# A change to a kernel

A Trainium2 kernel in raw Bass. Each change is traced through the code before it is run; then its result is given, and at the end why.

## The inputs

From the reference program:

~~~python
D_MODEL = 1024
BATCH = 1
SEQ = 1024
DEPTH = 1
N_META = 16
WINDOW = 128
BLOCK = 128
PREFIX = BLOCK
PAD_FRONT = PREFIX - N_META
ATT_HEADS = 8
ATT_KV_HEADS = 2
ATT_HEAD_DIM = 64
ATT_GROUP = ATT_HEADS // ATT_KV_HEADS
ATT_Q = ATT_HEADS * ATT_HEAD_DIM
ATT_KV = ATT_KV_HEADS * ATT_HEAD_DIM
DN_HEADS = 4
DN_HEAD_DIM = 128
DN_W = DN_HEADS * DN_HEAD_DIM
DN_CHUNK = 64
CONV_WIDTH = 4
D_FF = -(-8 * D_MODEL // (3 * 256)) * 256
RMS_EPS = 1e-6
IN_SIZES = (ATT_Q, ATT_KV, ATT_KV, DN_W, DN_W, DN_W, DN_W, DN_HEADS, DN_HEADS, D_MODEL, D_MODEL)
IN_WIDTH = ATT_Q + 2 * ATT_KV + 4 * DN_W + 2 * DN_HEADS + 2 * D_MODEL
kernel_name = "hybrid_swa_sink_gated_deltanet_parallel"
_drawn_inputs = setup_inputs
def setup_inputs(seed: int = 0) -> dict:
    key = jax.random.key(seed)
    ks = jax.random.split(key, 20)
    f32 = jnp.float32
    nrm = lambda k, shape, scale: jax.random.normal(k, shape, f32) * scale
    gain = lambda k, shape: 1.0 + 0.02 * jax.random.normal(k, shape, f32)
    dt = jnp.exp(jax.random.uniform(ks[5], (DEPTH, DN_HEADS), f32, jnp.log(1e-3), jnp.log(1e-1)))
    return {
        "x": nrm(ks[0], (BATCH, SEQ, D_MODEL), 1.0),
        "meta_tokens": nrm(ks[1], (N_META, D_MODEL), 1.0),
        "w_in": nrm(ks[2], (DEPTH, D_MODEL, IN_WIDTH), D_MODEL ** -0.5),
        "b_in": nrm(ks[3], (DEPTH, IN_WIDTH), 0.02),
        "conv_w": nrm(ks[4], (DEPTH, CONV_WIDTH, 3 * DN_W), CONV_WIDTH ** -0.5),
        "a_log": jnp.log(jax.random.uniform(ks[6], (DEPTH, DN_HEADS), f32, 1.0, 16.0)),
        "dt_bias": dt + jnp.log(-jnp.expm1(-dt)),
        "dn_norm_w": gain(ks[7], (DEPTH, DN_HEAD_DIM)),
        "att_sinks": nrm(ks[8], (DEPTH, ATT_HEADS), 1.0),
        "w_att_out": nrm(ks[9], (DEPTH, ATT_Q, D_MODEL), ATT_Q ** -0.5),
        "w_dn_out": nrm(ks[10], (DEPTH, DN_W, D_MODEL), DN_W ** -0.5),
        "w_out": nrm(ks[11], (DEPTH, D_MODEL, D_MODEL), D_MODEL ** -0.5),
        "norm_mix_pre": gain(ks[12], (DEPTH, D_MODEL)),
        "norm_mix_post": gain(ks[13], (DEPTH, D_MODEL)),
        "norm_ffn_pre": gain(ks[14], (DEPTH, D_MODEL)),
        "norm_ffn_post": gain(ks[15], (DEPTH, D_MODEL)),
        "w_ffn_in": nrm(ks[16], (DEPTH, D_MODEL, 2 * D_FF), D_MODEL ** -0.5),
        "w_ffn_out": nrm(ks[17], (DEPTH, D_FF, D_MODEL), D_FF ** -0.5),
    }
def setup_inputs(seed=0):
    import zlib
    import numpy as np
    out = dict(_drawn_inputs(seed))
    spreads = {}
    factors = {'dn_norm_w': 3.496,
     'att_sinks': 8.0,
     'norm_mix_post': 3.344,
     'norm_ffn_pre': 3.471,
     'norm_ffn_post': 4.973}
    for name, (base, spread) in spreads.items():
        noise = np.random.default_rng([zlib.crc32(name.encode()), seed]).standard_normal(out[name].shape)
        drawn = base * np.exp(spread * noise) if base else spread * noise
        out[name] = __import__('jax').numpy.asarray(drawn.astype(out[name].dtype))
    for name, factor in factors.items():
        out[name] = (out[name] * factor).astype(out[name].dtype)
    return out
~~~

## The kernel

This version passes the check below. Parts that the changes do not touch are left out, as marked.

~~~python
import concourse.bass as bass
from concourse import mybir
import numpy as np
F32 = mybir.dt.float32
F32R = mybir.dt.float32r
ACT = mybir.ActivationFunctionType
ALU = mybir.AluOpType
AX = mybir.AxisListType
P = 128
D = 1024
KT = D // P
TOK = 1024
NT = TOK // P
META = 16
LW = META + TOK
HALF = 512
THIRD = 352
LAST = LW - 2 * THIRD
FF = 2816
EPS = 1e-6
NEG = -1.0e30
DH = 4
HD = 64
# ... lines 24 to 29 stand in the diff
DELTA_OPS = [("KS", 0), ("P1", 1), ("DnT", 2), ("D2", 0), ("D2T", 1), ("VN", 2), ("D4", 0), ("D4T", 1), ("M2", 2),
             ("dS", 0), ("D8", 1), ("P2", 2), ("M3", 0), ("M4", 1), ("B", 2), ("BT", 0), ("gam", 1),
             ("B2", 2), ("B2T", 0), ("Ninv", 1), ("W2", 2), ("oT", 0), ("KK", 1), ("B4", 2), ("KQ", 0),
             ("W3", 2), ("vT", 0), ("TT", 2), ("kT", 0)]
SCAN = ["KS", "VN", "P1", "dS", "P2", "oT"]
FRONT = ["gam", "KK", "KQ", "vT", "kT"]
META_OPS = ["gam", "KK", "vT", "kT", "DnT", "D2", "D2T", "D4", "D4T", "M2", "D8", "M3", "M4", "VN", "dS"]
ATT_OPS = ["S00", "S01", "O0", "S10", "S11", "O1"]
def lane_of(op):
    return dict(DELTA_OPS)[op]
def ops_in(step, lane):
    every = [o for o, l in DELTA_OPS if l == lane]
    front = [o for o in every if o in FRONT]
    scan = [o for o in every if o in SCAN]
# ... lines 44 to 50 stand in the diff
    lane = lane_of(op)
    if isinstance(c, int):
        order = [o for step in range(NT + 2) for o in ops_in(step, lane)]
        return order.index((op, c)) + 1
    step = c + (op in SCAN) - (op in FRONT)
    every = [o for o, l in DELTA_OPS if l == lane]
    done = len(ops_in(0, lane)) + len(ops_in(1, lane))
    return (step - 2) * len(every) + (done + every.index(op) + 1)
def att_filled(op, c):
    return (c - 1) * len(ATT_OPS) + (ATT_OPS.index(op) + 2)
def build(nc, x, meta, w_in, b_in, conv_w, a_log, dt_bias, dn_norm_w, att_sinks, w_att, w_dn, w_out,
          n_pre, n_post, f_pre, f_post, w_fi, w_fo, out):
    qkv_d = nc.dram_tensor("qkv_scratch", [12, P, LW], F32, kind="Internal").ap()
    gate_d = nc.dram_tensor("gate_scratch", [16, P, TOK], F32, kind="Internal").ap()
    x2_d = nc.dram_tensor("x2_scratch", [8, P, TOK], F32, kind="Internal").ap()
# ... lines 66 to 76 left out
        def take(name, shape, dt=F32):
            n = 4 * int(np.prod(shape[1:]))
            t = at(name, shape, dt, cur[0])
            cur[0] += (n + 31) // 32 * 32
            assert cur[0] <= start + size, (name, cur[0] - start, size)
            return t
# ... lines 83 to 94 left out
    params = keep("params", [P, P])
# ... lines 96 to 108 left out
    small = keep("small", [P, 96])
# ... lines 110 to 117 left out
    take = region(R0, R1 - R0)
    h_hi = take("h_hi", [P, KT, LW], F32R)
    h_lo = take("h_lo", [P, KT, LW], F32R)
    take = region(R1, R2 - R1)
# ... lines 122 to 133 left out
    take = region(R2, R3 - R2)
# ... lines 135 to 138 left out
    take = region(R3, end - R3)
    xsq = take("x_square", [P, 2, D])
    take = region(R2 - 4 * NT * D, 4 * NT * D)
    xin = take("x_in", [P, NT, D])
    take = region(R2, R3 - R2)
    rawc = take("conv_in", [P, 2, 3 + LW])
    cv = take("conv_sum", [P, 2, LW])
    cs = take("stored", [P, 2, LW])
    take = region(R3, end - R3)
    sqc = take("qk_squares", [P, 2, LW])
# ... lines 149 to 155 stand in the diff
                 B4="X5", D4T="X6", M1="X7", M3="X7", W1="X7", W3="X7", M2="X8", M4="X8", W2="X8")
# ... lines 157 to 163 stand in the diff
    take = region(R0, R1 - R0)
    y_hi = take("y_hi", [P, KT, TOK], F32R)
    y_lo = take("y_lo", [P, KT, TOK], F32R)
    take = region(R1, R2 - R1)
    m_hi = take("m_hi", [P, KT, TOK], F32R)
    m_lo = take("m_lo", [P, KT, TOK], F32R)
    take = region(R2, R3 - R2)
    gin = take("gates_in", [P, 2, 2, TOK])
    mt = take("merge_parts", [P, 2, TOK])
    take = region(R2, R3 - R2)
    oT = take("o_T", [P, KT, TOK])
    take = region(R3, end - R3)
    sqt = take("square", [P, 2, TOK])
    rb = take("rms_bc", [P, TOK])
    acc = at("square_sum", [P, TOK], F32, R0 + 4 * KT * TOK)
    take = region(R0, R1 - R0)
    xtok = take("x_tokens", [P, NT, D])
    take = region(R1, R2 - R1)
    f_hi = take("f_hi", [P, KT, TOK], F32R)
    f_lo = take("f_lo", [P, KT, TOK], F32R)
    take = region(R0, R1 - R0)
    u_hi = take("u_hi", [P, KT, TOK], F32R)
    u_lo = take("u_lo", [P, KT, TOK], F32R)
    take = region(R2, R3 - R2)
    facc = take("ffn_sum", [P, KT, TOK])
    take = region(R3, end - R3)
    sg = take("silu_gate", [P, TOK])
    up = take("hidden", [P, TOK])
    take = region(R1, R2 - R1)
    x2b = take("x2_back", [P, KT, TOK])
# ... lines 194 to 196 left out
    def sem(name):
        return nc.alloc_semaphore(name)
    raw_in = [sem("raw_in0"), sem("raw_in1")]
    w_hi, w_lo = sem("w_hi"), sem("w_lo")
    mm_done = sem("mm_done")
    evac = [sem("evac0"), sem("evac1")]
    x_in = [sem("x_in0"), sem("x_in1")]
    x_sum, x_rs, x_nrm, x_tr, x_wt, x_hi, x_lo = (sem("x_sum"), sem("x_rs"), sem("x_nrm"), sem("x_tr"), sem("x_wt"),
                                                  sem("x_hi"), sem("x_lo"))
    par_in, par_tr, par_ok, wd_in, wd_h, wd_l = (sem("par_in"), sem("par_tr"), sem("par_ok"), sem("wd_in"),
                                                 sem("wd_h"), sem("wd_l"))
    consts, bc_in = sem("consts"), sem("bc_in")
    conv_in, conv_ok, silu_ok = sem("conv_in"), sem("conv_ok"), sem("silu_ok")
    dz_ok, gz_ok = sem("dz_ok"), sem("gz_ok")
    stored = [sem("stored0"), sem("stored1")]
    dab_cp, dab_tr = sem("dab_cp"), sem("dab_tr")
    dab_mm, dab_add, dab_act, dab_g, cum_mm, cols_ok = (sem("dab_mm"), sem("dab_add"), sem("dab_act"), sem("dab_g"),
                                                        sem("cum_mm"), sem("cols_ok"))
    full = [sem("lane0_full"), sem("lane1_full"), sem("lane2_full")]
    free = [sem("lane0_read"), sem("lane1_read"), sem("lane2_read")]
    s_full, s_free, p_full, p_free = sem("score_full"), sem("score_read"), sem("probT_full"), sem("probT_read")
    qkv_in = [sem("qkv_in0"), sem("qkv_in1")]
    qk_sq, qk_sum, norm_ok, col_ok = sem("qk_sq"), sem("qk_sum"), sem("norm_ok"), sem("col_ok")
    sq_ok, rr_ok, a1_ok, a2_ok, dt_ok, dl_ok, dlb_ok, de_ok, m1_ok, w1_ok, dn_ok = (
        sem("sq_ok"), sem("rr_ok"), sem("a1_ok"), sem("a2_ok"), sem("dt_ok"), sem("dl_ok"), sem("dlb_ok"),
        sem("de_ok"), sem("m1_ok"), sem("w1_ok"), sem("dn_ok"))
    o_ok, osq_ok, ored_ok, of_ok, on_ok = sem("o_ok"), sem("osq_ok"), sem("ored_ok"), sem("of_ok"), sem("on_ok")
    win_ok, sc_ok, nm_ok, ex_ok, rec_ok, pr_ok = (sem("win_ok"), sem("sc_ok"), sem("nm_ok"), sem("ex_ok"),
                                                  sem("rec_ok"), sem("pr_ok"))
    pcopy = sem("pcopy")
    y_h, y_l, gate_in = sem("y_h"), sem("y_l"), [sem("gate_in0"), sem("gate_in1")]
    mrg, m_h, m_l = sem("mrg"), sem("m_h"), sem("m_l")
    o_sq, o_sum, xt_in = sem("o_sq"), sem("o_sum"), sem("xt_in")
    n_mm, n_add, n_pow, n_dg, n_bc, n_rb = (sem("n_mm"), sem("n_add"), sem("n_pow"), sem("n_dg"), sem("n_bc"),
                                            sem("n_rb"))
    xt_ps, x2_ok, x2_st, fw, f_h, f_l = (sem("xt_ps"), sem("x2_ok"), sem("x2_st"), sem("fw"), sem("f_h"),
                                         sem("f_l"))
# ... lines 234 to 241 stand in the diff
        if isinstance(value, int) and value <= 0:
            return
        eng.wait_ge(s, value)
    def settle(eng):
        eng.wait_ge(consts, 1)
    def steps(eng, first, last, body, peel=0):
        for n in range(first, first + peel):
            body(n, n // 2, n % 2)
        s = first + peel
        if s == last:
            return
        assert (last - s) % 2 == 0
        if last - s == 2:
            for n in (s, s + 1):
                body(n, n // 2, n % 2)
            return
        with eng.Fori(0, (last - s) // 2) as i:
            for u in (0, 1):
                body(i * 2 + (s + u), i + (s + u) // 2, (s + u) % 2)
# ... lines 261 to 267 left out
    def banks(b, n=2):
        return ps[:, b:b + n, :].rearrange("p a b -> p (a b)")
    def split_hi(n1, m1, u1):
        wait(nc.scalar, raw_in[u1], (m1 + 1) * 48)
        wait(nc.scalar, mm_done, n1 - 1)
        nc.scalar.activation(whi[:, u1], raw[:, u1], ACT.Copy).then_inc(w_hi, 1)
    def split_lo(n1, m1, u1):
        wait(nc.vector, w_hi, n1 + 1)
        nc.vector.tensor_tensor(wlo[:, u1], raw[:, u1], whi[:, u1].bitcast(F32), ALU.subtract).then_inc(w_lo, 1)
    def after(n, m, u):
        return (n + 1, m + u, 1 - u)
    def dense(n, m, u, hi, lo, c0, nk=KT, meta_cols=False, ks=None, bank=0, arrive=None):
        if ks is None:
            wait(nc.tensor, w_lo, n + 1)
            wait(nc.tensor, evac[u], m)
            ks = list(range(nk))
        groups = [(4 * u + bank + b, c0 + b * HALF, HALF) for b in range(2)]
        if meta_cols:
            groups = [(4 * u + b, b * THIRD, (THIRD, THIRD, LAST)[b]) for b in range(3)]
        def chunk(k, b, c, w):
            for i, (a, mv) in enumerate(((whi, hi), (whi, lo), (wlo, hi))):
                last = MM(ps[:, b, 0:w], a[:, u, k, :], mv[:, k, c:c + w],
                          start=(k == ks[0] and i == 0), stop=(k == ks[-1] and i == 2))
            return last
        if arrive:
            for k in ks:
                arrive(k)
                for b, c, w in groups:
                    last = chunk(k, b, c, w)
        else:
            for b, c, w in groups:
                for k in ks:
                    last = chunk(k, b, c, w)
        return last
# ... lines 302 to 304 left out
    def _(sp):
# ... lines 306 to 310 left out
        for dst, cnt, src in ((GRP, 18, b_in[K0:DAB0]), (R_BG, 16, b_in[G0:G0 + 2048]), (R_PRE, 8, n_pre),
                              (R_POST, 8, n_post), (R_FPRE, 8, f_pre), (R_FPOST, 8, f_post), (R_DNW, 1, dn_norm_w),
                              (R_CONV, 48, conv_w.rearrange("k c -> (k c)"))):
            sp.dma_start(prow[dst:dst + cnt, :], src.rearrange("(t p) -> t p", p=P)).then_inc(par_in, 16)
        def load(n, m, u, pieces):
            wait(sp, w_lo, n - 1)
            for dst, src in pieces:
                sp.dma_start(dst, src).then_inc(raw_in[u], 48 // len(pieces))
# ... lines 319 to 322 left out
        def q_w2(n, m, u):
            j = n - N_Q
            wait(sp, w_lo, n - 1)
# ... lines 326 to 333 left out
        def merge_w(n, m, u):
            wait(sp, w_lo, n - 1)
            c = (n - N_MERGE) * P
            for g in range(2):
                src = w_att[g * GRP * HD:(g + 1) * GRP * HD, bass.ds(c, P)].rearrange("(j p) c -> p j c", p=HD)
                sp.dma_start(raw[g * HD:(g + 1) * HD, u, 0:4, :], src).then_inc(raw_in[u], 16)
# ... lines 340 to 350 left out
        for dst, src in ((dab_b, b_in[DAB0:DAB0 + 8]), (dtb, dt_bias), (alog, a_log), (sink, att_sinks)):
            sp.dma_start(dst[:], src.rearrange("(a c) -> a c", a=1).to_broadcast([P, src.shape[0]])).then_inc(bc_in, 16)
# ... lines 353 to 380 left out
        steps(sp, N_G + 2, N_MERGE, g_step)
        g_step(N_MERGE, N_MERGE // 2, 0)
        g_step(N_MERGE + 1, N_MERGE // 2, 1)
        sp.wait_ge(mm_done, N_MERGE)
# ... lines 385 to 387 left out
        def chunk_load(c, m, u):
            if isinstance(c, int) and c == 2:
                sp.wait_ge(full[lane_of("dS")], filled("dS", 0))
            elif not (isinstance(c, int) and c == 1):
                wait(sp, full[lane_of("P1")], filled("P1", c - 2))
            sp.dma_start(qkv[:, u], qkv_d[:, :, bass.ds((c - 1) * P + META, P)].rearrange("t p c -> p t c")
                         ).then_inc(qkv_in[u], 16)
# ... lines 395 to 402 stand in the diff
            for g in range(2):
                sp.dma_start(gin[:, u, g, :], gate_d[bass.ds(j + 8 * g, 1)].rearrange("a p c -> p (a c)")
                             ).then_inc(gate_in[u], 16)
        gates_load(N_MERGE, N_MERGE // 2, 0)
        gates_load(N_MERGE + 1, N_MERGE // 2, 1)
# ... lines 408 to 410 left out
        steps(sp, N_MERGE + 2, N_OUT, merge_step)
        out_w(N_OUT, N_OUT // 2, 0)
        out_w(N_OUT + 1, N_OUT // 2, 1)
        sp.wait_ge(mm_done, N_OUT)
        sp.dma_start(xtok[:], x.rearrange("(t p) d -> p t d", p=P)).then_inc(xt_in, 16)
        steps(sp, N_OUT + 2, N_FF, out_w)
# ... lines 417 to 425 left out
        n0 = N_FF
        for gi, sz in enumerate(FF_GROUPS):
            in_w, out_w2 = ffn_weights(n0, sum(FF_GROUPS[:gi]), sz)
            if gi == 0:
# ... lines 430 to 432 left out
                sp.dma_start(x2_d.rearrange("t p c -> p t c"), oT[:]).then_inc(x2_st, 16)
# ... lines 434 to 439 left out
        sp.wait_ge(mm_done, n0 - KT)
        sp.dma_start(x2b[:], x2_d.rearrange("t p c -> p t c")).then_inc(x2_back, 16)
# ... lines 442 to 447 left out
    def _(pool):
# ... lines 449 to 542 left out
        def lower(c, L=P):
            pool.wait_ge(dn_ok, c + 1)
            g.tensor_tensor(buf["En"][0:L, :, 0:L], buf["t1"][0:L, :, 0:L], buf["Dn"][0:L, :, 0:L],
                            ALU.subtract).then_inc(de_ok, 1)
        def plus_one(dst, src, c, signal, L=P):
            pool.wait_ge(free[lane_of(src)], filled(src, c))
            g.tensor_tensor(buf[dst][0:L, :, 0:L], buf[src][0:L, :, 0:L],
                            ident[0:L, 0:L].unsqueeze(1).to_broadcast([L, DH, L]), ALU.add).then_inc(signal, 1)
        def out_norm(c, u):
# ... lines 552 to 560 left out
            g.tensor_tensor(buf["on"][:], buf["op"][:], OF.unsqueeze(2).to_broadcast([P, DH, P]),
                            ALU.mult).then_inc(on_ok, 1)
        def windows(c, u, first=False):
            if not first:
                pool.wait_ge(s_full, att_filled("O1", c - 2))
# ... lines 566 to 568 left out
        def probs(c, i):
            pool.wait_ge(rec_ok, (c - 1) * 4 + (i + 1))
            pb = prob[:, i % 2]
            g.tensor_tensor(pb, pb, small[:, 56 + 2 * (i % 2):58 + 2 * (i % 2)].unsqueeze(2)
                            .to_broadcast([P, 2, META + 2 * P]), ALU.mult).then_inc(pr_ok, 1)
# ... lines 574 to 596 left out
        pool.wait_ge(s_free, 1)
# ... lines 598 to 602 left out
        def merge_add(n, m, u):
            pool.wait_ge(evac[u], m + 1)
            wait(pool, m_l, n - N_MERGE)
            g.tensor_tensor(mt[:, 0, :], mt[:, 0, :], mt[:, 1, :], ALU.add).then_inc(mrg, 1)
        steps(pool, N_MERGE, N_OUT, merge_add, peel=2)
        def sum_squares(base, acc):
            pool.wait_ge(o_sq, base + 2)
            g.tensor_tensor(acc[:], sqt[:, 0, :], sqt[:, 1, :], ALU.add).then_inc(o_sum, 2)
            for k in range(2, KT - 1):
                g.drain()
                pool.wait_ge(o_sq, base + k + 1)
                g.tensor_tensor(acc[:], acc[:], sqt[:, k % 2, :], ALU.add).then_inc(o_sum, 1)
        sum_squares(0, acc)
        sum_squares(KT, acc)
        n0 = N_FF
        done = 0
        for sz in FF_GROUPS:
            def hidden_lo(j, m, u, done=done, n0=n0):
                pool.wait_ge(u_h, j + (done + 1))
                g.tensor_tensor(u_lo[:, bass.ds(j, 1), :].rearrange("p a c -> p (a c)"), up[:],
                                u_hi[:, bass.ds(j, 1), :].rearrange("p a c -> p (a c)").bitcast(F32),
                                ALU.subtract).then_inc(u_l, 1)
            steps(pool, 0, sz, hidden_lo)
# ... lines 626 to 631 stand in the diff
        def x_square(t, m, u):
            act.wait_ge(x_in[u], (m + 1) * 16)
            if not (isinstance(t, int) and t < 2):
                act.wait_ge(x_rs, t - 1)
            if isinstance(t, int) and t == 0:
                src, w = xmeta[:], META
            else:
                src, w = xin[:, bass.ds(t - 1, 1), :].rearrange("p a c -> p (a c)"), P
            settle(act)
            a.activation(xsq[0:w, u, :], src, ACT.Square, accum_out=small[0:w, u:u + 1]).then_inc(x_sum, 1)
        def x_high(t, u, c, w=P):
            act.wait_ge(x_wt, t + 1)
            settle(act)
            a.activation(h_hi[:, :, bass.ds(c, w)], xw[:, u, 0:KT * w].rearrange("p (k c) -> p k c", k=KT),
                         ACT.Copy).then_inc(x_hi, 1)
# ... lines 647 to 659 left out
        a.activation(wd_hi[:], wd_raw[:], ACT.Copy).then_inc(wd_h, 1)
        def bias(base, j):
            return params[:, bass.ds(j + base, 1)]
        def kv_out(n, m, u):
            split_hi(*after(n, m, u))
            act.wait_ge(mm_done, n + 1)
            dst = (ak, av)[n]
# ... lines 667 to 669 left out
            a.activation(dst[:, c + 2 * THIRD:], ps[:, 4 * u + 2, 0:LAST], ACT.Identity,
                         bias=params[:, GRP + n:GRP + n + 1]).then_inc(evac[u], 1)
        kv_out(0, 0, 0)
        kv_out(1, 0, 1)
        def q_out(n, m, u):
            split_hi(*after(n, m, u))
            act.wait_ge(mm_done, n + 1)
            settle(act)
            a.activation(aq[:, bass.ds(n - N_Q, 1), :].rearrange("p a c -> p (a c)"), banks(4 * u), ACT.Identity,
                         bias=bias(0, n - N_Q)).then_inc(evac[u], 1)
# ... lines 680 to 692 left out
        def dn_out(n, m, u):
# ... lines 694 to 698 left out
            act.wait_ge(mm_done, n + 1)
# ... lines 700 to 703 left out
            a.activation(rawc[:, u, 3 + 2 * THIRD:], ps[:, 4 * u + 2, 0:LAST], ACT.Identity,
                         bias=b).then_inc(evac[u], 1)
# ... lines 706 to 722 left out
        def gate_out(n, m, u):
# ... lines 724 to 728 left out
            a.drain().then_inc(evac[u], 1)
# ... lines 730 to 739 left out
        a.activation(dabe[:, :, 0:4], dabe[:, :, 0:4], ACT.Ln, bias=1.0).then_inc(dab_act, 1)
# ... lines 741 to 748 left out
        def copy_of(op, c, L=P, dst=None):
            lane = lane_of(op)
            act.wait_ge(full[lane], filled(op, c))
            a.activation(buf[dst or op][0:L, :, 0:L], delta_bank(op)[0:L, :, 0:L], ACT.Copy).then_inc(free[lane], 1)
        def decays(c, L):
            act.wait_ge(a2_ok, c + 1)
            a.activation(buf["DL"][0:L, :, 0:L], buf["DL"][0:L, :, 0:L], ACT.Exp).then_inc(dl_ok, 1)
            act.wait_ge(a1_ok, c + 1)
            a.activation(buf["DT"][0:L, :, 0:L], buf["DT"][0:L, :, 0:L], ACT.Exp).then_inc(dt_ok, 1)
        def exps(c, i):
            act.wait_ge(nm_ok, (c - 1) * 4 + (i + 1))
            s = i % 2
            for h in range(2):
                a.activation(prob[:, s, h, :], prob[:, s, h, :], ACT.Exp, scale=HD ** -0.5,
                             bias=tiny[:, 56 + 4 * s + h:57 + 4 * s + h], accum_out=tiny[:, 64 + 4 * s + h:65 + 4 * s + h])
            a.activation(tiny[:, 66 + 4 * s:68 + 4 * s], tiny[:, 58 + 4 * s:60 + 4 * s], ACT.Exp).then_inc(ex_ok, 1)
        def probs_T(c, kv):
            act.wait_ge(p_full, (c - 1) * 2 + (kv + 2))
            a.activation(pt[0:META, 0, :], ps[0:META, APB, :], ACT.Copy)
            a.activation(pt[:, 1:3, :], ps[:, APB + 1:APB + 3, :], ACT.Copy).then_inc(p_free, 1)
        def att_out(c, kv):
            act.wait_ge(s_full, att_filled(f"O{kv}", c))
            settle(act)
            a.activation(ya[kv * HD:(kv + 1) * HD, :, bass.ds((c - 1) * P, P)],
                         ps[kv * HD:(kv + 1) * HD, AS, :].rearrange("p (j c) -> p j c", j=GRP),
                         ACT.Copy).then_inc(s_free, 1)
# ... lines 775 to 777 left out
        act.wait_ge(full[lane_of("VN")], filled("VN", 0))
        a.activation(buf["vn"][0:META], delta_bank("VN")[0:META], ACT.Copy).then_inc(free[lane_of("VN")], 1)
        decays(1, P)
        def out_squares(c):
            act.wait_ge(free[lane_of("P2")], filled("P2", c))
# ... lines 783 to 786 left out
        def mixer(c, m, u, scan, front):
# ... lines 788 to 794 left out
            if scan:
# ... lines 796 to 803 left out
            copy_of("Ninv", c)
            att_out(c, 0)
            copy_of("B4", c)
            exps(c, 2)
            exps(c, 3)
# ... lines 809 to 823 stand in the diff
            settle(act)
            a.activation(m_hi[:, bass.ds(n - N_MERGE, 1), :].rearrange("p a c -> p (a c)"), mt[:, 0, :],
                         ACT.Copy).then_inc(m_h, 1)
        steps(act, N_MERGE, N_OUT, merge_hi, peel=0)
        def square(src, idx, u, signal=True):
# ... lines 829 to 837 stand in the diff
            if isinstance(n, int) and n == N_OUT:
                act.wait_ge(m_l, KT)
            square(banks(4 * u), n - N_OUT, u)
            a.activation(oT[:, bass.ds(n - N_OUT, 1), :].rearrange("p a c -> p (a c)"), banks(4 * u),
                         ACT.Copy).then_inc(evac[u], 1)
        steps(act, N_OUT, N_FF, out_evac, peel=2)
        root(1)
        split_hi(*after(N_FF, N_FF // 2, 0))
        for k in range(KT):
            act.wait_ge(x2_ok, k + 1)
            a.activation(f_hi[:, k, :], oT[:, k, :], ACT.Copy, scale=params[:, R_FPRE + k:R_FPRE + k + 1]
# ... lines 849 to 858 stand in the diff
                    a.activation(sg[:], sg[:], ACT.Silu).then_inc(sg_ok, 1)
                else:
                    j = m - n0 // 2
                    act.wait_ge(up_ok, j + (done + 1))
# ... lines 863 to 869 stand in the diff
            def split_square(n, m, u, n1=n1):
                if not (isinstance(n, int) and n == n1 + KT - 1):
                    split_hi(*after(n, m, u))
                if not (isinstance(n, int) and n == n1):
                    k = n - n1 - 1
                    act.wait_ge(fa_ok, k + 1)
                    square(facc[:, bass.ds(k, 1), :].rearrange("p a c -> p (a c)"), k + 2 * KT, 1 - u)
            if gi < 2:
                steps(act, n1, n1 + KT, only_split)
            else:
                steps(act, n1, n1 + KT - 2, split_square, peel=2)
                for n in (n1 + KT - 2, n1 + KT - 1):
# ... lines 882 to 888 stand in the diff
            if t >= NT // 2 and t % 2:
                continue
            act.wait_ge(ot_ps, t + 1)
            if t >= 4:
                act.wait_ge(out_st[t % 4], t // 4 * 16)
            a.activation(otile[:, t % 4, :], banks(2 * (t % 4)), ACT.Copy).then_inc(ot_ok[t % 4], 1)
    @block.vector
    def _(dve):
        v = nc.vector
        dve.wait_ge(par_tr, 1)
        v.tensor_copy(params[:, 0:NROWS], ps[:, 3, 0:NROWS]).then_inc(par_ok, 1)
        v.drain()
        def x_norm(t, u):
            dve.wait_ge(x_rs, t + 1)
            if isinstance(t, int) and t == 0:
                src, w = xmeta[:], META
            else:
                src, w = xin[:, bass.ds(t - 1, 1), :].rearrange("p a c -> p (a c)"), P
            v.tensor_scalar(xn[0:w, u, :], src, small[0:w, 6 + u:7 + u], None, ALU.mult).then_inc(x_nrm, 1)
        def x_weight(t, u, w=P):
# ... lines 909 to 911 left out
            v.tensor_tensor(xw[:, u, 0:KT * w].rearrange("p (k c) -> p k c", k=KT),
                            banks(4 + 2 * u)[:, 0:KT * w].rearrange("p (k c) -> p k c", k=KT),
                            params[:, R_PRE:R_PRE + KT].unsqueeze(2).to_broadcast([P, KT, w]),
                            ALU.mult).then_inc(x_wt, 1)
# ... lines 916 to 932 left out
        v.tensor_tensor(wd_lo[:], wd_raw[:], wd_hi[:].bitcast(F32), ALU.subtract).then_inc(wd_l, 1)
# ... lines 934 to 936 left out
        def conv(n, m, u):
            split_lo(*after(n, m, u))
            j = n - N_DN
            dve.wait_ge(evac[u], m + 1)
# ... lines 941 to 949 left out
        steps(dve, N_DN, N_DZ, conv, peel=2)
# ... lines 951 to 955 left out
        v.tensor_tensor(dabx[:], ps[:, 3, 0:8 * (NT + 1)].rearrange("p (t c) -> p t c", c=8),
                        dab_b[:].unsqueeze(1).to_broadcast([P, NT + 1, 8]), ALU.add).then_inc(dab_add, 1)
        dve.wait_ge(qk_sum, 2 * DH)
        v.tensor_scalar(rr[:].rearrange("p t c -> p (t c)"), ps[:, 7, 0:8 * (NT + 1)], EPS, None,
                        ALU.add).then_inc(norm_ok, 1)
# ... lines 961 to 1038 left out
        evac_of("dS", 0, lambda b: v.tensor_copy(buf["S"][:], b))
# ... lines 1040 to 1048 left out
        def z_rows(c, u):
# ... lines 1050 to 1053 left out
                last = v.scalar_tensor_tensor(buf["Z"][:, h, :], delta_bank("KS")[:, h, :], scols[:, u, 8 + h:9 + h],
                                              buf[f"vb{u}"][:, h, :], ALU.mult, ALU.add)
            last.then_inc(free[lane], 1)
# ... lines 1057 to 1059 left out
        def state(c, u):
            lane = lane_of("dS")
            dve.wait_ge(full[lane], filled("dS", c))
            for h in range(DH):
                last = v.scalar_tensor_tensor(buf["S"][:, h, :], buf["S"][:, h, :], scols[:, u, 4 + h:5 + h],
                                              delta_bank("dS")[:, h, :], ALU.mult, ALU.add)
            last.then_inc(free[lane], 1)
            v.drain()
        def out_sum(c):
            evac_of("P2", c, lambda b: v.tensor_tensor(buf["op"][:], b, buf["o1"][:], ALU.add))
        def gated(c):
            evac_of("oT", c, lambda b: v.tensor_tensor(yd[:, :, bass.ds((c - 1) * P, P)], b,
                                                       gz[:, :, bass.ds((c - 1) * P, P)], ALU.mult))
        def scores(c, i):
            s = i % 2
            dve.wait_ge(s_full, att_filled(["S00", "S01", "S10", "S11"][i], c))
# ... lines 1076 to 1078 left out
            v.tensor_tensor(pb, ps[:, AS:AS + 2, 0:META + 2 * P],
                            mask[:].unsqueeze(1).to_broadcast([P, 2, META + 2 * P]), ALU.add).then_inc(s_free, 1)
# ... lines 1081 to 1088 left out
            v.tensor_tensor(tiny[:, 58 + 4 * s:60 + 4 * s], sink[:, kh:kh + 2], t0, ALU.subtract).then_inc(nm_ok, 1)
        def denominators(c, i):
# ... lines 1091 to 1095 left out
            v.reciprocal(small[:, 56 + 2 * s:58 + 2 * s], tiny[:, 76 + 2 * s:78 + 2 * s]).then_inc(rec_ok, 1)
        def mixer(c, m, u, scan, front):
# ... lines 1098 to 1118 left out
            if scan:
                gated(c - 1)
# ... lines 1121 to 1127 left out
                diagonal(c + 1)
            scores(c, 3)
            if front:
                values(c + 1, w)
            denominators(c, 2)
# ... lines 1133 to 1150 stand in the diff
            dve.wait_ge(mm_done, n + 1)
            dve.wait_ge(gate_in[u], (m - N_MERGE // 2 + 1) * 32)
            v.tensor_tensor(mt[:, 0, :], banks(4 * u), gin[:, u, 0, :], ALU.mult)
            v.tensor_tensor(mt[:, 1, :], banks(4 * u + 2), gin[:, u, 1, :], ALU.mult).then_inc(evac[u], 1)
            dve.wait_ge(m_h, n - N_MERGE + 1)
            v.tensor_tensor(m_lo[:, bass.ds(n - N_MERGE, 1), :].rearrange("p a c -> p (a c)"), mt[:, 0, :],
                            m_hi[:, bass.ds(n - N_MERGE, 1), :].rearrange("p a c -> p (a c)").bitcast(F32),
                            ALU.subtract).then_inc(m_l, 1)
        steps(dve, N_MERGE, N_OUT, merge_mul)
        steps(dve, N_OUT, N_FF, lambda n, m, u: split_lo(*after(n, m, u)))
        def rms(r):
            dve.wait_ge(n_add, r)
            v.reciprocal(rb[:], rb[:]).then_inc(n_rb, 1)
            v.drain()
        rms(1)
        def f_low(k):
            dve.wait_ge(f_h, k + 1)
            v.scalar_tensor_tensor(f_lo[:, k, :], oT[:, k, :], params[:, R_FPRE + k:R_FPRE + k + 1],
                                   f_hi[:, k, :].bitcast(F32), ALU.mult, ALU.subtract).then_inc(f_l, 1)
        def weighted(k):
            v.scalar_tensor_tensor(oT[:, k, :], oT[:, k, :], params[:, R_POST + k:R_POST + k + 1], rb[:],
                                   ALU.mult, ALU.mult)
        split_lo(*after(N_FF, N_FF // 2, 0))
        weighted(0)
        for k in range(KT):
            v.drain()
            dve.wait_ge(xt_ps, k + 1)
            v.tensor_tensor(oT[:, k, :], oT[:, k, :], banks(2), ALU.add).then_inc(x2_ok, 1)
            if k + 1 < KT:
# ... lines 1180 to 1190 stand in the diff
                dve.wait_ge(mm_done, n + 1)
                if u == 0:
                    v.tensor_tensor(sg[:], banks(0), rb[:], ALU.mult).then_inc(gr_ok, 1)
                    v.drain().then_inc(evac[0], 1)
                else:
                    wait(dve, u_l, j + done)
                    v.tensor_tensor(up[:], banks(4), rb[:], ALU.mult).then_inc(evac[1], 1)
# ... lines 1198 to 1204 stand in the diff
                    split_lo(*after(n, m, u))
                dve.wait_ge(mm_done, n + 1)
                dst = facc[:, bass.ds(n - n1, 1), :].rearrange("p a c -> p (a c)")
                if gi == 0:
                    if isinstance(n, int) and n == n1:
                        dve.wait_ge(x2_st, 16)
                    last = v.tensor_copy(dst, banks(4 * u))
                else:
                    last = v.tensor_tensor(dst, dst, banks(4 * u), ALU.add)
                last.then_inc(evac[u], 1)
                if gi == 2:
                    v.drain().then_inc(fa_ok, 1)
            if gi == 0:
                steps(dve, n1, n1 + KT, down, peel=2)
            elif gi == 1:
                v.drain()
                steps(dve, n1, n1 + KT, down)
            else:
                v.drain()
                steps(dve, n1, n1 + KT - 2, down)
                down(n1 + KT - 2, (n1 + KT - 2) // 2, 0)
# ... lines 1226 to 1240 stand in the diff
            dve.wait_ge(ot_ps, t + 1)
            dve.wait_ge(out_st[t % 4], 16)
            v.tensor_copy(otile[:, t % 4, :], banks(2 * (t % 4))).then_inc(ot_ok[t % 4], 1)
    @block.tensor
    def _(pe):
# ... lines 1246 to 1248 left out
        def x_tile(t, m, u, w=P):
            pe.wait_ge(x_nrm, t + 1)
            if not (isinstance(t, int) and t < 2):
                pe.wait_ge(x_wt, t - 1)
            for k in range(KT):
                last = TR(banks(4 + 2 * u)[:, k * w:(k + 1) * w], xn[0:w, u, k * P:(k + 1) * P], ident[0:w, 0:w])
# ... lines 1255 to 1258 left out
        for n in range(2):
            dense(n, 0, n, h_hi, h_lo, META, meta_cols=True).then_inc(mm_done, 1)
        steps(pe, N_Q, N_DN, lambda n, m, u: dense(n, m, u, h_hi, h_lo, META).then_inc(mm_done, 1))
        def conv_in_mm(n, m, u):
            dense(n, m, u, h_hi, h_lo, META, meta_cols=True).then_inc(mm_done, 1)
# ... lines 1264 to 1275 left out
        pe.wait_ge(evac[0], N_DZ // 2)
# ... lines 1277 to 1283 left out
        plain = lambda n, m, u: dense(n, m, u, h_hi, h_lo, META).then_inc(mm_done, 1)
# ... lines 1285 to 1299 left out
        for u in range(2):
            pe.wait_ge(evac[u], N_MERGE // 2)
# ... lines 1302 to 1305 left out
        def fill(op, c, L, make, *waits):
            lane = lane_of(op)
            pe.wait_ge(free[lane], filled(op, c) - 1) if not (isinstance(c, int) and filled(op, c) == 1) else None
# ... lines 1309 to 1313 left out
            last.then_inc(full[lane], 1)
        def ready(op, c):
            return free[lane_of(op)], filled(op, c)
        def own(op, c, u, L=P, *waits):
            q = lambda t: qkv[:, u, t, 0:L]
            X = lambda k, h: buf[k][0:L, h, 0:L]
            bank = lambda h: delta_bank(op)[0:L, h, 0:L]
# ... lines 1321 to 1338 left out
        def scan_of(op, c, u, *waits):
            q = lambda t: qkv[:, u, t, :]
            X = lambda k, h: buf[k][:, h, :]
            pair = dict(KS=lambda h: (q(4 + h), X("S", h)), VN=lambda h: (X(f"TT{u}", h), X("Z", h)),
                        dS=lambda h: (X(f"kd{u}", h), X("vn", h)), P1=lambda h: (q(h), X("S", h)),
                        P2=lambda h: (X(f"attT{u}", h), X("vn", h)))
            if op == "oT":
                fill(op, c, P, lambda h: TR(delta_bank(op)[:, h, :], X("on", h), ident[:]), *waits)
            else:
                fill(op, c, P, lambda h: MM(delta_bank(op)[:, h, :], *pair[op](h), start=True, stop=True), *waits)
# ... lines 1349 to 1370 left out
        def att_out(c, kv, u):
            op = f"O{kv}"
            pe.wait_ge(s_free, att_filled(op, c) - 1)
# ... lines 1374 to 1399 left out
        def mixer(c, m, u, scan, front):
# ... lines 1401 to 1437 left out
            own("B4", c, u, P, ready("B2T", c))
            if front:
                own("KQ", c + 1, w)
            own("W3", c, u, P, ready("B4", c), ready("W2", c))
# ... lines 1442 to 1444 left out
            own("TT", c, u, P, ready("Ninv", c), ready("W3", c))
            prob_T(c, 2)
            if front:
                own("kT", c + 1, w)
            prob_T(c, 3)
            att_out(c, 1, u)
        def last_scan(c, u):
# ... lines 1452 to 1468 stand in the diff
                for b in range(2):
                    last = MM(ps[:, 6 + b, :], ones[:], src[:, b * HALF:(b + 1) * HALF],
                              start=(s is o_sum), stop=(s is o_sq))
            last.then_inc(n_bc, 1)
            pe.drain().then_inc(o_sum, 1)
        def out_tile(n, m, u):
            first = isinstance(n, int) and n == N_OUT
            arrive = (lambda k: pe.wait_ge(m_l, k + 1)) if first else None
            dense(n, m, u, m_hi, m_lo, 0, arrive=arrive).then_inc(mm_done, 1)
        steps(pe, N_OUT, N_FF, out_tile, peel=2)
        rms(1)
        def residual(k):
            if k:
                pe.wait_ge(x2_ok, k)
            for t in range(NT):
                last = TR(banks(2)[:, t * P:(t + 1) * P], xtok[:, t, k * P:(k + 1) * P], ident[:])
# ... lines 1485 to 1487 left out
        for u in range(2):
            pe.wait_ge(evac[u], N_FF // 2)
        for u in range(2):
            pe.wait_ge(w_lo, N_FF + 1 + u)
        pe.wait_ge(n_rb, 1)
# ... lines 1493 to 1498 stand in the diff
                    for i, (a, mv) in enumerate(((whi, f_hi), (whi, f_lo), (wlo, f_hi))):
                        last = MM(ps[:, 4 * u + b, :], a[:, u, k, :], mv[:, k, b * HALF:(b + 1) * HALF],
# ... lines 1501 to 1507 stand in the diff
                  lambda n, m, u: dense(n, m, u, f_hi, f_lo, 0).then_inc(mm_done, 1))
            n1 = n0 + 2 * sz
            def down(n, m, u, n1=n1, gi=gi, sz=sz, done=done):
                arrive = (lambda k: pe.wait_ge(u_l, done + k + 1)) if isinstance(n, int) and n == n1 else None
                dense(n, m, u, u_hi, u_lo, 0, nk=sz, arrive=arrive).then_inc(mm_done, 1)
            steps(pe, n1, n1 + KT, down, peel=2)
# ... lines 1514 to 1523 stand in the diff
                last = TR(banks(2 * (t % 4))[:, k * P:(k + 1) * P], facc[:, k, t * P:(t + 1) * P], ident[:])
            last.then_inc(ot_ps, 1)
    block.__exit__(None, None, None)
_INS = ["x", "meta_tokens", "w_in", "b_in", "conv_w", "a_log", "dt_bias", "dn_norm_w", "att_sinks", "w_att_out",
# ... lines 1528 to 1545 left out
~~~

## The check

Each version is built for the chip and then run in the instruction-level simulator with its race detector on. The run must end, and the outputs must be finite and agree with the reference within bounds. A version can fail by a data race, a semaphore race, a deadlock, NaN or inf, wrong values, a read of memory that it has not written, or a refusal by the build. The simulator fills memory that was never written with NaN and refuses most reads of bytes that still belong to an earlier tile.

## Change 1, to the kernel above

~~~diff
--- before.py
+++ after.py
@@ -24,6 +24,7 @@
 GRP = 4
 Q0, K0, V0, DN0, DZ0, DAB0, G0 = 0, 512, 640, 768, 2304, 2816, 2824
 N_KV, N_Q, N_DN, N_DZ, N_G, N_MERGE, N_OUT, N_FF = 0, 2, 6, 18, 22, 38, 46, 54
+POOL_ADDS = 3
 FF_GROUPS = [8, 8, 6]
 R_BIAS, R_BG, R_PRE, R_POST, R_FPRE, R_FPOST, R_DNW, R_CONV = 0, 22, 38, 46, 54, 62, 70, 71
 NROWS = R_CONV + 48
@@ -44,7 +45,7 @@
     if step == 0:
         return [(o, 0) for o in META_OPS if lane_of(o) == lane] + [(o, 1) for o in front]
     if step == NT + 1:
-        return [(o, NT) for o in scan]
+        return [(o, NT) for o in scan if o != "dS"]
     part = [o for o in every if (step > 1 or o not in scan) and (step < NT or o not in front)]
     return [(o, step + (o in front) - (o in scan)) for o in part]
 def filled(op, c):
@@ -149,7 +150,7 @@
     take = region(R0, R1 - R0)
     qkv = take("qkv", [P, 2, 12, P])
     names = ["X1", "X2", "X3", "X4", "X5", "X6", "X7", "X8", "En", "Ninv", "TT0", "t1", "DT", "DL", "attT0",
-             "vb0", "kd0", "Z", "vn", "o1", "op", "osq", "on", "S"]
+             "vb0", "kd0", "Z", "vn", "o1", "osq", "S"]
     buf = {k: take("b_" + k, [P, DH, P]) for k in names}
     vwin.append(take("v_window1", [P, 2, P]))
     where = dict(Dn="X1", B="X1", DnT="X2", BT="X2", D2="X3", D8="X3", B2="X3", D2T="X4", B2T="X4", D4="X5",
@@ -157,7 +158,7 @@
     for k, v in where.items():
         buf[k] = buf[v]
     take = region(R3, end - R3)
-    buf.update({k: take("b_" + k, [P, DH, P]) for k in ("TT1", "attT1", "vb1", "kd1")})
+    buf.update({k: take("b_" + k, [P, DH, P]) for k in ("TT1", "attT1", "vb1", "kd1", "op", "on")})
     take = region(R2, R3 - R2)
     ya = take("y_att", [P, GRP, TOK])
     yd = take("y_dn", [P, DH, TOK])
@@ -234,8 +235,12 @@
     gr_ok = sem("gr_ok")
     sg_ok, up_ok, u_h, u_l = sem("sg_ok"), sem("up_ok"), sem("u_h"), sem("u_l")
     fa_ok, x2_back, x3_ok = sem("fa_ok"), sem("x2_back"), sem("x3_ok")
+    o_sc, x3_pool = sem("o_sc"), sem("x3_pool")
     ot_ps, ot_ok = sem("ot_ps"), [sem(f"ot_ok{i}") for i in range(4)]
     out_st = [sem(f"out_st{i}") for i in range(4)]
+    yd_ok = sem("yd_ok")
+    Y_PARTS = [(ya, slice(0, TOK), slice(0, 4)), (yd, slice(0, TOK - P), slice(4, 8)),
+               (yd, slice(TOK - P, TOK), slice(4, 8))]
     TR = nc.tensor.transpose
     MM = nc.tensor.matmul
     def wait(eng, s, value):
@@ -395,8 +400,8 @@
         steps(sp, 1, NT + 1, chunk_load, peel=2)
         def gates_load(n, m, u):
             if isinstance(n, int) and n < N_MERGE + 2:
-                sp.wait_ge(y_l, 2)
-                sp.wait_ge(y_h, 2)
+                sp.wait_ge(y_l, 3)
+                sp.wait_ge(y_h, 3)
             else:
                 sp.wait_ge(mrg, n - N_MERGE - 1)
             j = n - N_MERGE
@@ -626,6 +631,13 @@
             done += sz
             n0 += 2 * sz + KT
         sum_squares(2 * KT, rb)
+        pool.wait_ge(x2_back, 16)
+        for b in range(2):
+            half_of = slice(b * HALF, (b + 1) * HALF)
+            for k in range(POOL_ADDS):
+                pool.wait_ge(o_sc, b * KT + k + 1)
+                last = g.tensor_tensor(facc[:, k, half_of], facc[:, k, half_of], x2b[:, k, half_of], ALU.add)
+            last.then_inc(x3_pool, 1)
     @block.scalar
     def _(act):
         a = nc.scalar
@@ -809,15 +821,19 @@
             copy_of("TT", c, dst=f"TT{u}")
             probs_T(c, 1)
             att_out(c, 1)
+        def y_high(i):
+            src, dst, k = Y_PARTS[i]
+            a.activation(y_hi[:, k, dst], src[:, :, dst], ACT.Copy).then_inc(y_h, 1)
         def last_scan(c, u):
             copy_of("VN", c, dst="vn")
+            act.wait_ge(s_free, att_filled("O1", NT))
+            act.wait_ge(full[lane_of("P2")], filled("P2", c))
+            y_high(0)
             out_squares(c)
+            y_high(1)
+            act.wait_ge(yd_ok, 1)
+            y_high(2)
         mixer_steps(act, mixer, last_scan)
-        act.wait_ge(full[lane_of("oT")], filled("oT", NT))
-        act.wait_ge(s_free, att_filled("O1", NT))
-        a.activation(y_hi[:, 0:4, :], ya[:], ACT.Copy).then_inc(y_h, 1)
-        act.wait_ge(free[lane_of("oT")], filled("oT", NT))
-        a.activation(y_hi[:, 4:8, :], yd[:], ACT.Copy).then_inc(y_h, 1)
         def merge_hi(n, m, u):
             split_hi(*after(n, m, u))
             act.wait_ge(mrg, n - N_MERGE + 1)
@@ -829,9 +845,9 @@
             settle(act)
             wait(act, o_sum, idx - 1)
             a.activation(sqt[:, u, :], src, ACT.Square, scale=float(D) ** -0.5).then_inc(o_sq, 1)
-        def root(r):
+        def root(r, cut=slice(0, TOK)):
             act.wait_ge(n_bc, r)
-            a.activation(rb[:], banks(6), ACT.Sqrt, bias=small[:, 5:6]).then_inc(n_add, 1)
+            a.activation(rb[:, cut], banks(6)[:, cut], ACT.Sqrt, bias=small[:, 5:6]).then_inc(n_add, 1)
         def out_evac(n, m, u):
             split_hi(*after(n, m, u))
             act.wait_ge(mm_done, n + 1)
@@ -849,10 +865,12 @@
                          ).then_inc(f_h, 1)
             square(oT[:, k, :], KT + k, k % 2)
         root(2)
+        for n in (N_FF + 2, N_FF + 3):
+            split_hi(n, n // 2, n % 2)
         n0, done = N_FF, 0
         for gi, sz in enumerate(FF_GROUPS):
             def gate(n, m, u, n0=n0, done=done):
-                if not (isinstance(n, int) and n == N_FF):
+                if not (isinstance(n, int) and n < N_FF + 3):
                     split_hi(*after(n, m, u))
                 if u == 0:
                     act.wait_ge(gr_ok, m - n0 // 2 + (done + 1))
@@ -863,7 +881,7 @@
                     settle(act)
                     a.activation(u_hi[:, bass.ds(j, 1), :].rearrange("p a c -> p (a c)"), up[:],
                                  ACT.Copy).then_inc(u_h, 1)
-            steps(act, n0, n0 + 2 * sz, gate, peel=2)
+            steps(act, n0, n0 + 2 * sz, gate, peel=4)
             n1 = n0 + 2 * sz
             def only_split(n, m, u):
                 split_hi(*after(n, m, u))
@@ -882,7 +900,8 @@
                     split_square(n, n // 2, n % 2)
                 act.wait_ge(fa_ok, KT)
                 square(facc[:, KT - 1, :], 3 * KT - 1, 1)
-                root(3)
+                for b in range(2):
+                    root(3, slice(b * HALF, (b + 1) * HALF))
             done += sz
             n0 = n1 + KT
         for t in range(NT):
@@ -1133,18 +1152,22 @@
             if front:
                 keys(c + 1, w)
             denominators(c, 3)
+        def y_low(i):
+            src, dst, k = Y_PARTS[i]
+            dve.wait_ge(y_h, i + 1)
+            v.tensor_tensor(y_lo[:, k, dst], src[:, :, dst], y_hi[:, k, dst].bitcast(F32),
+                            ALU.subtract).then_inc(y_l, 1)
         def last_scan(c, u):
             z_rows(c, u)
             state_out(c, u)
-            state(c, u)
             out_sum(c)
-            gated(c)
+            for i in range(3):
+                if i == 2:
+                    gated(c)
+                    v.drain().then_inc(yd_ok, 1)
+                y_low(i)
         dve.wait_ge(gz_ok, 1)
         mixer_steps(dve, mixer, last_scan)
-        for i, src in enumerate((ya, yd)):
-            dve.wait_ge(y_h, i + 1)
-            v.tensor_tensor(y_lo[:, 4 * i:4 * i + 4, :], src[:], y_hi[:, 4 * i:4 * i + 4, :].bitcast(F32),
-                            ALU.subtract).then_inc(y_l, 1)
         def merge_mul(n, m, u):
             split_lo(*after(n, m, u))
             v.drain()
@@ -1180,11 +1203,24 @@
                 weighted(k + 1)
             v.drain()
             f_low(k)
+        dve.wait_ge(n_bc, 2)
+        for u, dst in enumerate((sg, up)):
+            dve.wait_ge(mm_done, N_FF + 1 + u)
+            v.tensor_copy(dst[:], banks(4 * u)).then_inc(evac[u], 1)
+        for n in (N_FF + 2, N_FF + 3):
+            split_lo(n, n // 2, n % 2)
         rms(2)
+        v.tensor_tensor(sg[:], sg[:], rb[:], ALU.mult).then_inc(gr_ok, 1)
+        v.tensor_tensor(up[:], up[:], rb[:], ALU.mult)
+        v.drain()
+        dve.wait_ge(sg_ok, 1)
+        v.tensor_tensor(up[:], up[:], sg[:], ALU.mult).then_inc(up_ok, 1)
         n0, done = N_FF, 0
         for gi, sz in enumerate(FF_GROUPS):
             def prod(n, m, u, n0=n0, done=done):
-                if not (isinstance(n, int) and n == N_FF):
+                if isinstance(n, int) and n < N_FF + 2:
+                    return
+                if not (isinstance(n, int) and n == N_FF + 2):
                     split_lo(*after(n, m, u))
                 v.drain()
                 j = m - n0 // 2
@@ -1198,7 +1234,7 @@
                     v.drain()
                     dve.wait_ge(sg_ok, j + (done + 1))
                     v.tensor_tensor(up[:], up[:], sg[:], ALU.mult).then_inc(up_ok, 1)
-            steps(dve, n0, n0 + 2 * sz, prod, peel=2)
+            steps(dve, n0, n0 + 2 * sz, prod, peel=4)
             n1 = n0 + 2 * sz
             def down(n, m, u, n1=n1, gi=gi, split=True):
                 if split:
@@ -1226,15 +1262,18 @@
                 down(n1 + KT - 1, (n1 + KT - 1) // 2, 1, split=False)
             done += sz
             n0 = n1 + KT
-        rms(3)
         dve.wait_ge(x2_back, 16)
         for b in range(2):
             half_of = slice(b * HALF, (b + 1) * HALF)
+            dve.wait_ge(n_add, 3 + b)
+            v.reciprocal(rb[:, half_of], rb[:, half_of])
+            v.drain()
             for k in range(KT):
                 v.scalar_tensor_tensor(facc[:, k, half_of], facc[:, k, half_of],
-                                       params[:, R_FPOST + k:R_FPOST + k + 1], rb[:, half_of], ALU.mult, ALU.mult)
+                                       params[:, R_FPOST + k:R_FPOST + k + 1], rb[:, half_of],
+                                       ALU.mult, ALU.mult).then_inc(o_sc, 1)
             v.drain()
-            for k in range(KT):
+            for k in range(POOL_ADDS, KT):
                 last = v.tensor_tensor(facc[:, k, half_of], facc[:, k, half_of], x2b[:, k, half_of], ALU.add)
             last.then_inc(x3_ok, 1)
         for t in range(NT // 2 + 1, NT, 2):
@@ -1452,17 +1491,21 @@
             scan_of("KS", c, u, ready("TT", c))
             scan_of("P1", c, u)
             scan_of("VN", c, u, ready("KS", c))
-            scan_of("dS", c, u, ready("VN", c))
-            scan_of("P2", c, u)
+            scan_of("P2", c, u, ready("VN", c))
+            pe.wait_ge(s_free, att_filled("O1", NT))
+            pe.wait_ge(w_lo, N_MERGE + 1)
+            pe.wait_ge(y_l, 1)
+            dense(N_MERGE, N_MERGE // 2, 0, y_hi, y_lo, 0, ks=range(0, 4), bank=0)
             scan_of("oT", c, u, (on_ok, c))
         mixer_steps(pe, mixer, last_scan)
-        pe.wait_ge(y_l, 2)
+        pe.wait_ge(y_l, 3)
         def merge(n, m, u):
             wait(pe, w_lo, n + 1)
             wait(pe, evac[u], m)
-            dense(n, m, u, y_hi, y_lo, 0, ks=range(0, 4), bank=0)
+            if not (isinstance(n, int) and n == N_MERGE):
+                dense(n, m, u, y_hi, y_lo, 0, ks=range(0, 4), bank=0)
             dense(n, m, u, y_hi, y_lo, 0, ks=range(4, 8), bank=2).then_inc(mm_done, 1)
-        steps(pe, N_MERGE, N_OUT, merge)
+        steps(pe, N_MERGE, N_OUT, merge, peel=2)
         def rms(r):
             for src, s, value in ((acc if r < 3 else rb, o_sum, r * KT - 1), (sqt[:, 1, :], o_sq, r * KT)):
                 pe.wait_ge(s, value)
@@ -1493,6 +1536,8 @@
         for k in range(KT):
             if k + 1 < KT:
                 residual(k + 1)
+            if k == KT - 1:
+                rms(2)
             pe.wait_ge(f_l, k + 1)
             for u in range(2):
                 for b in range(2):
@@ -1501,7 +1546,6 @@
                                   start=(k == 0 and i == 0), stop=(k == KT - 1 and i == 2))
                 if k == KT - 1:
                     last.then_inc(mm_done, 1)
-        rms(2)
         n0, done = N_FF, 0
         for gi, sz in enumerate(FF_GROUPS):
             steps(pe, n0 + 2 * (gi == 0), n0 + 2 * sz,
@@ -1514,10 +1558,10 @@
             done += sz
             n0 = n1 + KT
         rms(3)
-        pe.wait_ge(n_rb, 3)
         for t in range(NT):
             if t % (NT // 2) == 0:
                 pe.wait_ge(x3_ok, 1 + t // (NT // 2))
+                pe.wait_ge(x3_pool, 1 + t // (NT // 2))
             if t >= 4:
                 pe.wait_ge(ot_ok[t % 4], 1)
             for k in range(KT):
~~~

### Trace

1. The diff, hunk by hunk.
 - `POOL_ADDS = 3` is added. `ops_in` drops ("dS", NT) from the last step.
 - `op` and `on` move from R0 to R3, after `kd1`. Semaphores `o_sc`, `x3_pool`, `yd_ok` and the `Y_PARTS` list appear.
 - SP: `gates_load` waits for `y_l`, `y_h` at 3.
 - Pool: adds `x2b` into `facc[:, 0:3]` per half.
 - ACT: three `y_high` parts inside `last_scan`; `root` takes a column cut; two early `split_hi`; `root(3)` runs in two halves.
 - DVE: `y_low` parts; early copies of tiles 54 and 55 into `sg`, `up`; halved reciprocal; `o_sc`; adds for k = 3..7 only.
 - PE: no last `dS`; early half of merge tile 38 in banks 0 and 1; `rms(2)` moves inside the k loop; `pe.wait_ge(n_rb, 3)` goes; a wait on `x3_pool` comes.

2. Lane counts without the last `dS`. At step NT+1, lane 0 holds KS, oT; lane 1 P1; lane 2 VN, P2. PE issues KS, P1, VN, P2, oT, which agrees lane by lane. DVE drops `state` with it, so `free[0]` loses one count on both sides. P2 now carries `ready("VN", c)`, the wait that dS had. The counts close.

3. Does early writing of `y_hi` and `y_lo` hit live R0 data? Offsets from R0: qkv 0..12288, X1..X8 to 28672, En, Ninv to 32768, TT0 32768, then t1, DT, DL, attT0, vb0, kd0, Z to 49152, vn, o1 to 53248, osq to 55296, S to 57344, v_window1 after it. `y_high(0)` fills 0..16384 behind `full[lane_of("P2")]`; KS, P1, VN and the own operations precede P2 on PE, and the Trainium skill's TensorE page states that matmuls complete in program order. `y_high(1)` and part 2 stay under 32768. `y_low(0)` covers TT0 through Z, whose last readers also precede P2.

4. `y_low(1)` writes `y_lo[:, 5, 0:896]` at 53248..56832, over osq and part of S. S was last read by P1. osq is written by ACT in `out_squares`, ahead of `y_high(1)`, so the wait for `y_h` at 2 orders that write. Whether Pool later reads osq for chunk 8 stands in left-out lines (783 to 786 and 552 to 560); no verdict is drawn there. `op` and `on`, which Pool and PE do use late, are now at R3 + 8192 and R3 + 10240; six buffers of 2048 bytes fill 12288, exactly what `sqt` and `rb` already take from R3.

5. Does the last scan lock up? PE waits `y_l` 1; DVE reaches `y_low(0)` after `out_sum(8)`, which needs only P2. ACT's `y_high(0)` needs P2 and O1 of chunk 8. Then `out_squares`, `y_high(1)`, and `yd_ok` from `gated(8)`, which needs oT, issued after the early dense. The chain has no cycle. The early dense uses banks 0 and 1; which banks AS and the lanes hold is left out, while the wait on `s_free` fits the score banks. Tile 38's weights are awaited with `w_lo` at 39, and `merge` skips only its first half.

6. Early FFN tiles. `sg` and `up` lie over `sqt[:, 0]` and `sqt[:, 1]`. DVE waits `n_bc` 2, posted after PE has read `sqt[:, 1]` and `acc`; that needs `o_sum` 15, so Pool is done too. Copies of banks 0-1 and 4-5 raise each `evac` once. `split_hi(56)` waits `mm_done` 55 and `split_hi(57)` 56; `gate` next splits at n = 57 (tile 58), as does `prod`. `gr_ok`, `sg_ok` and `up_ok` each reach 1 for j = 0, and n = 56 and 57 then ask for 2. At n = 57, `u_l` at 1 guards `up`. `rms(2)` at k = 7 needs `x2_ok` 8, fed by `residual(7)` issued at k = 6; its banks 6 and 7 are apart from 0, 1, 2, 3, 4, 5.

7. The final adds. Pool waits `o_sc` 1, 2, 3 for half 0 and 9, 10, 11 for half 1; DVE raises it once per k, 16 in all. DVE adds k = 3..7, Pool k = 0..2, disjoint. Pool waits `x2_back`. All operands are SBUF float32. PE waits for `x3_ok` and `x3_pool` per half. `facc` closes.

8. The removed `pe.wait_ge(n_rb, 3)` also protected PSUM. `rms(3)` puts the sums in `ps[:, 6 + b, :]`, banks 6 and 7. ACT's two roots read `banks(6)[:, cut]`: cut 0..512 is bank 6 and raises `n_add` to 3; cut 512..1024 is bank 7 and raises it to 4. Formerly `n_rb` 3 came after the whole root. What now stands between the bank 7 read and PE's reuse?

9. The output transposes write `banks(2 * (t % 4))`. For t = 0, 1, 2 that is banks 0 to 5. For t = 3 it is banks 6 and 7: k = 0..3 in bank 6, k = 4..7 in bank 7. Waits before t = 3: at t = 0, `x3_ok` 1 and `x3_pool` 1; the `ot_ok` wait applies only from t = 4. `x3_ok` 1 comes from DVE's b = 0 trip, which waited `dve.wait_ge(n_add, 3 + b)` = 3, hence only on the first root. `x3_pool` 1 follows `o_sc` 3, from that same trip.

10. Could another path order it? The second root's only signal is `n_add` 4, awaited by DVE in trip b = 1, whose product is `x3_ok` 2. PE asks for that at t = 4, after t = 3 is issued. ACT's copy of tile 0 follows both roots in its queue, but PE does not look at `ot_ok[0]` until t = 4. So the ACT read of bank 7 and the t = 3 transposes into bank 7 are unordered. In time the second root would normally finish long before, since DVE has a reciprocal, eight products and five adds first; no line enforces it. The Trainium skill's PSUM page says accesses by two engines to one bank and quadrant need a semaphore. Bank 6 is safe through `n_add` 3.

11. Weighing: counts, buffers and values hold in the printed lines; osq is undecided. The missing order on bank 7 exists on every run as an absent semaphore path, though an actual overlap is unlikely. A detector that follows semaphore order should report the ACT root read against the PE transpose of t = 3; the forecast is a data race, with some chance of passing if only real overlap is reported.

Verdict before the run: it fails with a data race (chance of passing: 19 in 100).

### Result

The version failed with a data race.

~~~text
RaceCondition: Single-core race (core 0)
READ(b_o1_120) without proper synchronization with prior op WRITE(b_o1_120) which is DVE instruction #586, but this READ is only synchronized with DVE instructions through #585.
Prior Instruction I-3584 : DVE TensorTensor wait:S[lane1_full]>=70 out=[dt.float32@b_o1_120_set:[[512, 128], [1, 512]]] in=[dt.float32@ps_set+3072:[[4096, 128], [1, 512]], dt.float32@scan_cols_71_set:[[40, 128], [1, 4], [0, 128]]] op=AluOpType.mult  update:S[lane1_read]++1
Current Instruction I-3586 : DVE TensorTensor wait:S[lane2_full]>=83 out=[dt.float32@b_op_128_set:[[512, 128], [1, 512]]] in=[dt.float32@ps_set+3584:[[4096, 128], [1, 512]], dt.float32@b_o1_120_set:[[512, 128], [1, 512]]] op=AluOpType.add  update:S[lane2_read]++1
~~~

## Trying a fix

The trace missed this fault. The message names two DVE instructions: I-3584 (#586), which waits for lane1_full at 70 and writes b_o1_120, and I-3586, which waits for lane2_full at 83, reads b_o1_120 and writes b_op_128. The second is `out_sum`; the first, the P1 product, is likely in the left-out `state_out`. Change 1 removed `state(c, u)` from DVE's `last_scan`, and with it the closing `v.drain()` of `state`. The read is therefore synchronised only through #585; P2's semaphore orders PE, not DVE's own write. A repair must complete that write before `out_sum`. A drain between the two calls does so without restoring the useless dS or touching the mixer. A second missing order is step 10's: PE must wait for `n_add` 4 before t = 3 writes bank 7.

~~~diff
--- before.py
+++ after.py
@@ -1161,4 +1161,5 @@
             z_rows(c, u)
             state_out(c, u)
+            v.drain()
             out_sum(c)
             for i in range(3):
@@ -1563,4 +1564,6 @@
                 pe.wait_ge(x3_ok, 1 + t // (NT // 2))
                 pe.wait_ge(x3_pool, 1 + t // (NT // 2))
+            if t == 3:
+                pe.wait_ge(n_add, 4)
             if t >= 4:
                 pe.wait_ge(ot_ok[t % 4], 1)
~~~

The drain stands where the removed one stood between the `o1` write and its read, and changes no count. The roots raise `n_add` to 1, 2, 3 and 4 without needing any output transpose, so PE's new wait cannot lock up and orders both halves' reads before t = 3. The main risk is a fault that the first one hid: a left-out reader of `osq` under `y_low(1)`, or the left-out bank assignment under the early dense. A pass is more likely than not. Chance of passing: 77 in 100.

The patched version passed the check.

The run confirms that the patched version passes the simulator's check; it was not run on a chip. The drain cures the reported fault and brings back only an order that the removed `state` call had supplied. The `n_add` hunk was not tested alone, so the pass does not prove it; it gives up the overlap of transpose t = 3 with the second root. That the writer stands in `state_out` was a guess at left-out lines, as were the two risks on `osq` and the early dense.

## Why change 1 failed

The deciding rule is the message's: a DVE read of a DVE write needs synchronisation. The Trainium skill's VectorE page likewise says that the automatic pipeline flush does not make a same-engine read-after-write safe. Before the change, the drain inside `state` protected the read in `out_sum`.

Chip harm is unclear: the VectorE page measured stale scalars and a stale tail, not a full 512-element reread that also waits on PE. No chip run is shown.

The trace in hindsight. The outcome was reached by a wrong cause: steps 8 to 11 blame bank 7, whereas the message names `o1`. Step 2 handled the removal of `state` by counts alone and passed over its `v.drain()`.

Step 11's forecast "should report the ACT root read against the PE transpose of t = 3" missed: the one race reported is DVE against DVE, and that run does not decide bank 7. Its "counts, buffers and values hold in the printed lines" claims too much: the write to `o1` is in left-out lines, but the drain deleted with `state` and the `o1` read in `out_sum` are both printed. Step 3's "last readers also precede P2" is false: P2 itself reads `attT{u}`, likely `attT0` for chunk 8; the wait on `full[lane_of("P2")]` covers it.

The bank 7 doubt was sound by the printed lines: no semaphore path ordered that read before the transposes. The patched version adds `pe.wait_ge(n_add, 4)` at t = 3, so it lacks that fault; no run shown reports it. The osq question of step 4 and the banks of step 5 rested on left-out lines; the patched version passes in the simulator with both untouched.

To carry over. When a call is deleted from a Vector engine sequence, list the drain inside it as well as its semaphore counts, and check whether the calls now adjacent write and read the same buffer.
